# A change to a kernel

A Trainium2 kernel in raw Bass. Each change is traced through the code before it is run; then its result is given, and at the end why.

## The inputs

From the reference program:

~~~python
D_MODEL = 1024
BATCH = 1
SEQ = 512
DEPTH = 1
D_MIX = D_MODEL
N_GROUPS = 4
GROUP_W = D_MIX // N_GROUPS
A_HEADS = 4
A_QK_DIM = GROUP_W // A_HEADS // 2
A_V_DIM = 2 * A_QK_DIM
B_HEADS = 4
B_HEAD_DIM = GROUP_W // B_HEADS
MOBA_BLOCK = 256
MOBA_TOPK = 3
C_HEADS = 4
C_V_DIM = GROUP_W // C_HEADS
C_K_DIM = C_V_DIM // 2
GLA_RANK = 16
GLA_TAU = 16.0
GLA_CHUNK = 64
D_WIDTH = GROUP_W
D_BLOCKS = 4
D_BLOCK_DIM = D_WIDTH // D_BLOCKS
CONV_W = 4
LRU_C = 8.0
N_EXPERTS = 32
TOP_K = 4
D_FF = D_MODEL
SWIGLU_ALPHA = 1.702
SWIGLU_LIMIT = 7.0
MOE_BLOCK = 128
Q_BLOCK = 128
EPS = 1e-6
A_Q = A_HEADS * 2 * A_QK_DIM
A_K = A_HEADS * 2 * A_QK_DIM
A_V = A_HEADS * A_V_DIM
B_Q = GROUP_W
B_K = GROUP_W
B_V = GROUP_W
C_Q = C_HEADS * C_K_DIM
C_K = C_HEADS * C_K_DIM
C_V = C_HEADS * C_V_DIM
C_G = GLA_RANK
C_R = C_HEADS * C_V_DIM
D_X = D_WIDTH
D_G = D_WIDTH
D_IN = A_Q + A_K + A_V + B_Q + B_K + B_V + C_Q + C_K + C_V + C_G + C_R + D_X + D_G
DEPTH_2 = 2
NSA_HEADS = 8
N_SELECT = 16
def setup_inputs(seed=0):
    out = dict(first_inputs(seed))
    for name, value in second_inputs(seed + 1).items():
        if name != "x":
            out[name + "_2"] = value
    return out
def setup_inputs(seed=0):
    import zlib
    import numpy as np
    out = dict(_drawn_inputs(seed))
    spreads = {}
    factors = {'a_q_gain': 6.613,
     'a_k_gain': 6.739,
     'a_lam_q1': 2.844,
     'a_lam_k1': 4.531,
     'a_lam_q2': 200.0,
     'b_q_gain': 8.0,
     'b_k_gain': 8.0,
     'c_b_g': 6.244,
     'c_out_gain': 6.771,
     'd_b_a': 8.0,
     'd_b_x': 8.0,
     'router_b': 4.732,
     'exp_b_up': 8.0,
     'exp_b_down': 8.0,
     'cmp_pos_k_2': 7.894,
     'mla_q_norm_2': 8.0,
     'mla_kv_norm_2': 3.315,
     'nsa_out_norm_2': 4.198,
     'mla_out_norm_2': 4.234,
     'mlp_norm_2': 2.885}
    for name, (base, spread) in spreads.items():
        noise = np.random.default_rng([zlib.crc32(name.encode()), seed]).standard_normal(out[name].shape)
        drawn = base * np.exp(spread * noise) if base else spread * noise
        out[name] = __import__('jax').numpy.asarray(drawn.astype(out[name].dtype))
    for name, factor in factors.items():
        out[name] = (out[name] * factor).astype(out[name].dtype)
    return out
~~~

## The kernel

This version passes the check below. Parts that the changes do not touch are left out, as marked.

~~~python
import math
from contextlib import ExitStack, contextmanager
import numpy as np
import concourse.bass as bass
from concourse import mybir
F32 = mybir.dt.float32
BF16 = mybir.dt.bfloat16
F32R = mybir.dt.float32r
I32 = mybir.dt.int32
U32 = mybir.dt.uint32
ALU = mybir.AluOpType
ACT = mybir.ActivationFunctionType
X = mybir.AxisListType.X
P = 128
S = 512
NT = S // P
D = 1024
ND = D // P
EPS = 1e-6
NEG = -1e30
COL = 512
SLOTS = 3
SLOT = ND * COL
PIECES = 4
A_HEADS, A_DK, A_DV = 4, 32, 64
B_HEADS, B_DK = 4, 64
C_HEADS, C_DK, C_DV, C_RANK, C_TAU = 4, 32, 64, 16, 16.0
SUB = 16
NSUB = P // SUB
DECAY_CLAMP = 60.0
W_D = 256
CONV_W = 4
LAM_INIT = 0.8 - 0.6 * math.exp(-0.3 * 0)
NE, TOPK, FF = 32, 4, 1024
BR = 32
PARTS = P // BR
FEWEST = 2
MAXB = S * TOPK // BR + FEWEST * NE - TOPK
LISTS = MAXB + 2
NO_PLACE = PARTS * S * TOPK
ROW_OF = (PARTS * S - 1) | NO_PLACE
YCOLS = D // PARTS
ALPHA, LIMIT = 1.702, 7.0
OUT_A, OUT_B = 0, 768
OUT_V, CR = 1536, 1792
LAYERS = 2
# ... lines 47 to 52 stand in the diff
RQ, RKV, DR, DN, DV2 = 256, 128, 32, 64, 64
DQ = DN + DR
FF2 = 4096
class Job:
    def __init__(self, mm, m, n, evac, eng, chunk=None, finish=None, needs=None):
        self.mm, self.m, self.n, self.evac, self.eng, self.chunk = mm, m, n, evac, eng, chunk
        self.finish, self.needs = finish, needs
def tiles(n):
    return range(NT) if n % 2 else range(NT - 1, -1, -1)
class Step:
    def __init__(self, i, q, k, v, out, gate=None):
        self.i, self.q, self.k, self.v, self.out, self.gate = i, q, k, v, out, gate
class Chain:
    def __init__(self, engine, sem):
        self.engine, self.sem, self.n = engine, sem, 0
    def __call__(self, instruction):
        self.n += 1
        instruction.then_inc(self.sem, 1)
        self.engine.wait_ge(self.sem, self.n)
def host_constants():
    p = np.arange(P)
    tok = np.arange(S)
    f32 = np.float32
    out = {}
    out["ident"] = np.eye(P, dtype=f32)
    out["causal_wide"] = np.concatenate([np.zeros((P, S - P)), np.where(p[None, :] <= p[:, None], 0.0, NEG)], axis=1).astype(f32)
    out["upper_incl"] = (p[:, None] <= p[None, :]).astype(f32)
    out["upper_strict"] = (p[:, None] < p[None, :]).astype(f32)
    out["iota"] = np.tile(np.arange(P, dtype=f32), (P, 1))
    place = PARTS * (tok.reshape(NT, P).T[:, :, None] + S * np.arange(TOPK)) - NO_PLACE
    out["place_no"] = place.reshape(P, NT * TOPK).astype(f32)
    out["place_base"] = (NO_PLACE + p[:, None] // BR).astype(f32)
    out["block_row"] = np.tile(BR * np.arange(P, dtype=f32), (P, 1))
    out["part_sum"] = np.tile(np.eye(NE, dtype=f32), (PARTS, 1))
    n = np.arange(CPAD)
    seen = (n[None, :] * CS + CB - 1 <= tok[:, None]) & (n[None, :] < NCMP)
    seen = np.ascontiguousarray(seen.reshape(NT, P, CPAD).transpose(1, 0, 2))
    out["cmp_mask"] = seen.astype(f32)
    out["cmp_bias"] = np.where(seen, 0.0, NEG).astype(f32)
    for name, dim in (("a", DK2), ("b", DR)):
        inv = (1.0 / (np.float32(10000.0) ** (np.arange(0, dim, 2, dtype=f32) / np.float32(dim)))).astype(f32)
# ... lines 94 to 99 left out
def plan_chunks(a):
# ... lines 101 to 114 left out
    for l in range(LAYERS):
# ... lines 116 to 120 left out
        plan.append((("up", l), [
            (0, 2 * H2 * DQ, a["w_q_up_2"][l].rearrange("(k p) n -> p k n", p=P), H2 * DQ),
            (2 * H2 * DQ, H2 * (DN + DV2), a["w_kv_up_2"][l].rearrange("(k p) n -> p k n", p=P), H2 * (DN + DV2)),
# ... lines 124 to 168 left out
def split_gemm_stage(k, name, jobs, banks=8, last_key=None, norm=None, beside=None, ready=None, wave=1, turns=0, tails=None, halved=None, loads=None, gain=None, inner=None, split_ahead=False):
# ... lines 170 to 179 left out
    with ExitStack() as ctx:
# ... lines 181 to 209 left out
        def _(pe):
# ... lines 211 to 223 left out
            def in_halves(first, tail):
                half = S // 2
                for h in range(2):
                    tail.wait_tiles(pe, h * NT // 2 + NT // 2)
                    for n, job in enumerate(jobs[first:first + NT], first):
                        if h == 0 and n == first + 2:
                            tail.turn(pe, NT - 1)
# ... lines 231 to 386 left out
class NormTurn:
    def __init__(self, k, name, parts, dst, ctx, bank, room):
# ... lines 389 to 394 left out
        self.squared, self.rooted, self.inverted, self.spread = (
            nc.alloc_semaphore(f"{name}_{s}") for s in ("squared", "rooted", "inverted", "spread"))
        self.turned, self.whole, self.hi_made, self.lo_made = (
            nc.alloc_semaphore(f"{name}_{s}") for s in ("turned", "whole", "hi_made", "lo_made"))
# ... lines 399 to 433 left out
                mm = nc.tensor.matmul(self.bank[i * self.per + j][:, t * P:(t + 1) * P], self.parts[i][0][:, t, j * P:(j + 1) * P],
                                      self.diagonal[n], start=True, stop=True)
                if t == NT - 1:
                    mm.then_inc(self.turned, 1)
    def scalar_halves(self, act):
        nc = self.k.nc
        for j in range(ND):
            scale, shift = self.columns(j)
            act.wait_ge(self.turned, j + 1)
            if self.shifts:
                if j >= 2:
                    act.wait_ge(self.lo_made, j - 1)
                nc.scalar.activation(self.y[j % 2], self.bank[j][:], ACT.Identity, scale=scale, bias=shift).then_inc(self.whole, 1)
                nc.scalar.activation(self.dst.hi[:, j, :], self.bank[j][:], ACT.Identity, scale=scale, bias=shift).then_inc(self.hi_made, 1)
            else:
                nc.scalar.activation(self.dst.hi[:, j, :], self.bank[j][:], ACT.Copy, scale=scale).then_inc(self.hi_made, 1)
    def vector_halves(self, dve):
        nc = self.k.nc
        for j in range(ND):
            scale, _ = self.columns(j)
            hi = self.dst.hi[:, j, :].bitcast(F32)
            dve.wait_ge(self.hi_made, j + 1)
            if self.shifts:
                dve.wait_ge(self.whole, j + 1)
                nc.vector.tensor_tensor(self.dst.lo[:, j, :], self.y[j % 2], hi, ALU.subtract).then_inc(self.lo_made, 1)
            else:
                nc.vector.scalar_tensor_tensor(self.dst.lo[:, j, :], self.bank[j][:], scale, hi, ALU.mult, ALU.subtract).then_inc(self.lo_made, 1)
    def wait_block(self, pe, j):
        pe.wait_ge(self.lo_made, j + 1)
class RowSums:
    def __init__(self, k, l, out_taken):
        alloc = k.nc.alloc_semaphore
        self.k, self.out_taken = k, out_taken
        self.squared, self.rooted, self.inverted = (alloc(f"row_{s}{l}") for s in ("squared", "rooted", "inverted"))
    def sync(self, sp):
        pass
    def square(self, act, t, i, made):
        rows = self.k.rows
        act.wait_ge(self.out_taken, made)
        if rows.order.index((t, i)) >= 1:
            act.wait_ge(self.squared, rows.order.index((t, i)))
# ... lines 475 to 482 stand in the diff
        if n == STEPS - 2:
            act.wait_ge(self.squared, NT)
            rows.root(0).then_inc(self.rooted, 1)
    def vector(self, dve, n):
        if n == STEPS - 1:
            dve.wait_ge(self.rooted, 1)
            self.k.rows.invert(0).then_inc(self.inverted, 1)
            dve.wait_ge(self.inverted, 1)
            for t in range(NT):
                self.k.rows.spread(t, 0)
class Rows:
    def __init__(self, k, parts, room, small):
        self.k, self.parts = k, parts
        self.w = parts[0].shape[2]
        self.ss, self.rms, self.inv = (small[:, i, :].rearrange("p (i t) -> p i t", t=NT) for i in range(3))
        self.junk = room[:, 0, 0:self.w // 2].bitcast(BF16)
        self.diagonal = [[room[:, 1 + i, t * P:(t + 1) * P] for t in range(NT)] for i in range(2)]
        self.order = [(t, 0) for t in range(NT)] + [(t, 1) for t in tiles(H2 // 2 - 1)]
    def square(self, t, i):
        return self.k.nc.scalar.activation(self.junk, self.parts[i][:, t, :], ACT.Square, accum_out=self.ss[:, i, t:t + 1])
    def root(self, i):
        return self.k.nc.scalar.activation(self.rms[:, i, :], self.ss[:, i, :], ACT.Sqrt, bias=self.k.eps[:], scale=1.0 / self.w)
    def invert(self, i):
        return self.k.nc.vector.reciprocal(self.inv[:, i, :], self.rms[:, i, :])
    def spread(self, t, i):
        return self.k.nc.vector.tensor_scalar(self.diagonal[i][t], self.k.ident[:], self.inv[:, i, t:t + 1], None, ALU.mult)
class RowsTurn(NormTurn):
    def __init__(self, k, name, parts, dst, bank):
        self.k, self.parts, self.dst, self.bank, self.shifts = k, parts, dst, bank, False
        self.per = parts[0][0].shape[2] // P
        self.squared, self.rooted, self.inverted, self.made, self.turned, self.hi_made, self.lo_made = (
            k.nc.alloc_semaphore(f"{name}_{s}") for s in ("squared", "rooted", "inverted", "made", "turned", "hi_made", "lo_made"))
    def scalar_sums(self, act):
        rows = self.k.rows
        late = rows.order[NT + 2:]
        for n, (t, i) in enumerate(late):
            if n >= 1:
                act.wait_ge(self.squared, n)
            rows.square(t, i).then_inc(self.squared, 1)
        act.wait_ge(self.squared, len(late))
        rows.root(1).then_inc(self.rooted, 1)
    def vector_diagonals(self, dve):
# ... lines 525 to 528 left out
        for t in range(NT):
            rows.spread(t, 1).then_inc(self.made, 1)
    def tensor(self, pe):
        for j in range(ND):
            i, c = j // self.per, j % self.per
            for t in range(NT):
                if i == 1 and c == 0:
                    pe.wait_ge(self.made, t + 1)
# ... lines 537 to 539 left out
class TileNorm:
    def __init__(self, k, name, ctx, xn, dst, bank, evac_done=None, rank=None, first=None, halves_ahead=False, junk=None, x_loaded=None, gain_loaded=None):
        self.k, self.xn, self.dst, self.bank, self.evac_done, self.rank, self.first = k, xn, dst, bank, evac_done, rank, first
        self.halves_ahead, self.junk, self.x_loaded, self.gain_loaded = halves_ahead, junk, x_loaded, gain_loaded
        self.squared, self.rooted, self.inverted, self.scaled, self.turned, self.hi_made, self.lo_made = (
            k.nc.alloc_semaphore(f"{name}_{s}") for s in ("squared", "rooted", "inverted", "scaled", "turned", "hi_made", "lo_made"))
        self.ss, self.rms, self.inv = (ctx.enter_context(k.nc.sbuf_tensor(f"{name}_{s}", [P, NT], F32)) for s in ("ss", "rms", "inv"))
    def square(self, act, t):
        k, nc = self.k, self.k.nc
        if self.first is not None:
            act.wait_ge(self.evac_done["dve"], self.rank[self.first + t] + 1)
        if self.x_loaded:
            act.wait_ge(self.x_loaded[t], 16)
        if t >= 1:
            act.wait_ge(self.squared, t)
            if self.junk is None:
                act.wait_ge(self.turned, 2 * t)
        junk = self.xn[0] if self.junk is None else self.junk
        nc.scalar.activation(junk[:, 0:D // 2].bitcast(BF16), k.x[:, t, :], ACT.Square, accum_out=self.ss[:, t:t + 1]).then_inc(self.squared, 1)
        act.wait_ge(self.squared, t + 1)
        nc.scalar.activation(self.rms[:, t:t + 1], self.ss[:, t:t + 1], ACT.Sqrt, bias=k.eps[:], scale=1.0 / D).then_inc(self.rooted, 1)
# ... lines 561 to 571 left out
    def turn(self, pe, t):
        nc = self.k.nc
        pe.wait_ge(self.scaled, t + 1)
        if t >= 1:
            pe.wait_ge(self.lo_made, 2 * t)
        for j in range(ND):
            tr = nc.tensor.transpose(self.bank[2 * j // ND][:, j % (ND // 2) * P:(j % (ND // 2) + 1) * P],
                                     self.xn[t % len(self.xn)][:, j * P:(j + 1) * P], self.k.ident[:])
            if j % (ND // 2) == ND // 2 - 1:
                tr.then_inc(self.turned, 1)
# ... lines 582 to 596 left out
    def scalar_after(self, act, n):
        if self.first is not None and 0 <= n - self.first < NT:
            self.square(act, n - self.first)
# ... lines 600 to 615 left out
    def tensor_before(self, pe, n):
        if self.dst is None:
            return
        if self.first is None:
            if 1 <= n < NT:
                if n + 1 < NT:
                    self.turn(pe, n + 1)
# ... lines 623 to 625 left out
        if 0 <= t < NT - 1 or (t == NT - 1 and not self.halves_ahead):
            self.turn(pe, t)
        if not self.halves_ahead and 0 <= n - self.first - NT < NT:
            self.wait_tiles(pe, n - self.first - NT + 1)
    def tensor(self, pe):
        self.turn(pe, 0)
        self.turn(pe, 1)
    def scalar_sums(self, act):
        self.square(act, 0)
        self.square(act, 1)
# ... lines 636 to 638 left out
    def scalar_halves(self, act):
        self.hi(act, 0)
        self.hi(act, 1)
        self.square(act, 2)
        self.square(act, 3)
# ... lines 644 to 655 left out
class RawTurn(TileNorm):
# ... lines 657 to 662 left out
    def turn(self, pe, t):
        k = self.k
        pe.wait_ge(self.x_loaded[t], 16)
        if t >= 1:
            pe.wait_ge(self.lo_made, 2 * t)
        for j in range(ND):
            tr = k.nc.tensor.transpose(self.bank[2 * j // ND][:, j % (ND // 2) * P:(j % (ND // 2) + 1) * P], k.x[:, t, j * P:(j + 1) * P], k.ident[:])
            if j % (ND // 2) == ND // 2 - 1:
                tr.then_inc(self.turned, 1)
# ... lines 672 to 675 left out
    def scalar_halves(self, act):
        self.hi(act, 0)
        self.hi(act, 1)
        self.square(act, 0)
        self.square(act, 1)
        self.hi(act, 2)
        self.square(act, 2)
        self.square(act, 3)
# ... lines 684 to 693 left out
class SummedTurn(RawTurn):
# ... lines 695 to 709 left out
    def square(self, act, t):
        act.wait_ge(self.added, self.whole(t))
        super().square(act, t)
    def turn(self, pe, t):
        k = self.k
        pe.wait_ge(self.added, self.whole(t))
        if t >= 1:
            pe.wait_ge(self.lo_made, 2 * t)
        for j in range(ND):
            tr = k.nc.tensor.transpose(self.bank[2 * j // ND][:, j % (ND // 2) * P:(j % (ND // 2) + 1) * P], k.x[:, t, j * P:(j + 1) * P], k.ident[:])
            if j % (ND // 2) == ND // 2 - 1:
                tr.then_inc(self.turned, 1)
    def tensor(self, pe):
        self.turn(pe, 0)
# ... lines 724 to 726 left out
    def inner(self, pe, n, i):
        if n + 1 < NT and i == ND // 2:
            self.turn(pe, n + 1)
    def scalar_halves(self, act):
        self.hi(act, 0)
        self.square(act, 0)
        self.hi(act, 1)
        self.square(act, 1)
        self.hi(act, 2)
        self.square(act, 2)
        self.hi(act, 3)
        self.square(act, 3)
# ... lines 739 to 755 left out
def norm_rows_stage(k, name, src, dst, gain, shift, store, hT=None, spill=None):
    nc = k.nc
    with ExitStack() as ctx:
        squared, rooted, inverted, gained, made = (nc.alloc_semaphore(f"{name}_{s}") for s in ("squared", "rooted", "inverted", "gained", "made"))
# ... lines 760 to 765 left out
        def _(sp):
            if spill is not None:
                sp.dma_start(spill[0:S, :].rearrange("(t p) d -> p t d", p=P), src[:]).then_inc(spilled, 16)
            for t in range(NT):
                sp.wait_ge(made, t + 1)
# ... lines 771 to 786 left out
        def _(dve):
            def shifted(t):
                dve.wait_ge(gained, t + 1)
                nc.vector.tensor_tensor(dst[:, t, :], dst[:, t, :], shift, ALU.add).then_inc(made, 1)
# ... lines 791 to 793 left out
            for t in range(NT):
                nc.vector.scalar_tensor_tensor(dst[:, t, :], src[:, t, :], inv[:, t:t + 1], gain, ALU.mult,
                                               ALU.mult).then_inc(made if shift is None else gained, 1)
# ... lines 797 to 804 left out
        def _(pe):
            for t in range(NT if hT is not None else 0):
                pe.wait_ge(made, t + 1)
# ... lines 808 to 813 left out
def attention_stage(k, name, steps, last_key=None, beside=None):
    nc = k.nc
    maps, n_steps = 2, len(steps)
    with ExitStack() as ctx:
        def sem(s):
            return nc.alloc_semaphore(f"{name}_{s}")
        def sb(s, shape):
            return ctx.enter_context(nc.sbuf_tensor(f"{name}_{s}", shape, F32))
# ... lines 822 to 835 left out
        def keys(n):
            return P * (steps[n].i + 1)
# ... lines 838 to 841 left out
            if aside:
                aside.sync(sp)
        @block.tensor
        def _(pe):
            def scores(n):
                st, b, nk = steps[n], n % 2, keys(n)
                if n >= 2:
                    pe.wait_ge(bias_ready, maps * (n - 1))
                for m in range(maps):
                    mm = nc.tensor.matmul(sc[b][:, m, 0:nk], st.q[m], st.k[m][:, 0:nk], start=True, stop=True)
                mm.then_inc(scores_ready, 1)
            def turn(n):
                st, b = steps[n], n % 2
                for m in range(maps):
                    pe.wait_ge(exp_ready, maps * n + m + 1)
                    if n >= 1:
                        pe.wait_ge((taken_act, taken_dve)[m], n)
                    for j in range(st.i + 1):
                        t = nc.tensor.transpose(tr[m][:, j * P:(j + 1) * P], p[:, b, m, j * P:(j + 1) * P], k.ident[:])
                    t.then_inc(turned, 1)
            def values(n):
                st, b = steps[n], n % 2
                if n >= 2:
                    pe.wait_ge(out_taken, n - 1)
                pe.wait_ge(taken_act, n + 1)
                pe.wait_ge(taken_dve, n + 1)
                for j in range(st.i + 1):
                    for m in range(maps):
                        mm = nc.tensor.matmul(ov[b][m * 64:(m + 1) * 64, 2 * P:3 * P], st.v(m, j),
                                              pt[:, b, m, j * P:(j + 1) * P], start=(j == 0), stop=(j == st.i))
                mm.then_inc(values_ready, 1)
            def back(n):
                b = n % 2
                pe.wait_ge(lifted, n + 1)
                nc.tensor.transpose(ov[b][:, 0:P], heads[:, b, :], k.ident[:]).then_inc(backed, 1)
            scores(0)
            scores(1)
            if name == "mix":
                run_idle(k, tr[0], 8)
            turn(0)
# ... lines 882 to 891 stand in the diff
                run_idle(k, tr[0], 3)
        @block.scalar
        def _(act):
            def exps(n):
                b, nk = n % 2, keys(n)
                if n >= 4:
                    act.wait_ge(inverted, n - 3)
                for m in range(maps):
                    act.wait_ge(bias_ready, maps * n + m + 1)
                    nc.scalar.activation(p[:, b, m, 0:nk], p[:, b, m, 0:nk], ACT.Exp, bias=neg[:, b, m:m + 1], scale=-1.0,
                                         accum_out=total[:, n % 4, m:m + 1]).then_inc(exp_ready, 1)
            def take(n):
                b, nk = n % 2, keys(n)
                if n >= 2:
                    act.wait_ge(values_ready, n - 1)
                act.wait_ge(turned, maps * n + 1)
                nc.scalar.activation(pt[:, b, 0, 0:nk], tr[0][:, 0:nk], ACT.Copy).then_inc(taken_act, 1)
            def lift(n):
                b = n % 2
                act.wait_ge(values_ready, n + 1)
                if n >= 2:
                    act.wait_ge(backed, n - 1)
                nc.scalar.activation(heads[:, b, :], ov[b][:, 2 * P:3 * P], ACT.Copy).then_inc(lifted, 1)
            exps(0)
            take(0)
            exps(1)
            for n in range(n_steps):
                if n + 1 < n_steps:
                    take(n + 1)
                if n + 2 < n_steps:
                    exps(n + 2)
                lift(n)
                if aside:
                    aside.scalar(act, n)
        @block.vector
        def _(dve):
            chain = Chain(dve, step_dve)
            def maxima(n):
                b, nk = n % 2, keys(n)
                dve.wait_ge(scores_ready, n + 1)
# ... lines 932 to 945 left out
            def inverses(n):
                st, c = steps[n], n % 4
# ... lines 948 to 954 left out
            def output(n):
                dve.wait_ge(backed, n + 1)
                steps[n].out(chain, ov[n % 2][:, 0:maps * 64].rearrange("p (m d) -> p m d", m=maps), inv[:, n % 4, :]).then_inc(out_taken, 1)
# ... lines 958 to 960 left out
            for n in range(n_steps):
                if n + 2 < n_steps:
                    maxima(n + 2)
                if n + 1 < n_steps:
# ... lines 965 to 970 left out
            output(n_steps - 1)
class MixRest:
    def __init__(self, k, tok, mod_rows, mod_dram, lru_x, lru_a, c_rms, dxg, ctx, out_taken, made):
# ... lines 974 to 978 left out
        self.k, self.mod_rows, self.mod_dram, self.out_taken, self.made = k, mod_rows, mod_dram, out_taken, made
        self.v = tok[:, :, OUT_A:OUT_A + 256].rearrange("p t (h w) -> p t h w", w=A_DV)
        self.squared, self.summed, self.rooted, self.inverted = (nc.alloc_semaphore(f"head_norm_{s}") for s in ("squared", "summed", "rooted", "inverted"))
# ... lines 982 to 994 left out
    def scalar(self, act, n):
        nc = self.k.nc
        if n == self.made:
            act.wait_ge(self.out_taken, self.made)
            nc.scalar.activation(self.sq[:], self.v, ACT.Square).then_inc(self.squared, 1)
        if n == self.made + 1:
# ... lines 1001 to 1014 left out
    def vector(self, dve, n):
# ... lines 1016 to 1023 left out
        if n == self.made - 2:
# ... lines 1025 to 1027 left out
        if n == self.made + 1:
            dve.wait_ge(self.squared, 1)
            nc.vector.tensor_reduce(self.ss[:], self.sq[:], X, ALU.add).then_inc(self.summed, 1)
        if n == self.made + 2:
# ... lines 1032 to 1042 left out
def opening_stage(k, a, tok, glow, dxg):
# ... lines 1044 to 1049 left out
    with ExitStack() as ctx:
        def sb(s, shape):
            return ctx.enter_context(nc.sbuf_tensor(f"open_{s}", shape, F32))
        def sem(s):
            return nc.alloc_semaphore(f"open_{s}")
# ... lines 1055 to 1063 left out
        made, c_loaded, b_loaded, ident_loaded, x_loaded = sem("made"), sem("c_loaded"), sem("b_loaded"), sem("ident_loaded"), [sem(f"x_loaded{t}") for t in range(NT)]
# ... lines 1065 to 1069 left out
        turn = [ctx.enter_context(nc.psum_tensor(f"open_turn{b}", [P, D], F32)) for b in range(2)]
# ... lines 1071 to 1082 left out
        def _(pe):
            def turn_rows(t):
# ... lines 1085 to 1089 left out
                for j in range(ND):
                    tr = nc.tensor.transpose(turn[t % 2][:, j * P:(j + 1) * P], xn[:, t % 2, j * P:(j + 1) * P], k.ident[:])
                tr.then_inc(turned, 1)
            def modulate(n):
                wait_chunk(k, pe, ("ada", n))
                (w,) = chunk_view(k, ("ada", n))
                if n == 0:
                    pe.wait_ge(spread, 1)
                    pe.wait_ge(b_loaded, 16)
                    pe.wait_ge(made, 2)
# ... lines 1100 to 1121 left out
        def _(act):
# ... lines 1123 to 1127 left out
            for t in range(NT):
# ... lines 1129 to 1133 left out
                if t == 0:
                    act.wait_ge(made, 1)
                nc.scalar.activation(rms[:, t:t + 1], ss[:, t:t + 1], ACT.Sqrt, bias=k.eps[:], scale=1.0 / D).then_inc(rooted, 1)
            for t in range(NT):
                act.wait_ge(turned, t + 1)
                nc.scalar.activation(y[:, :, :, t * P:(t + 1) * P], turn[t % 2][:].rearrange("p (a b s) -> p a b s", b=2, s=P),
# ... lines 1140 to 1150 left out
        def _(dve):
            nc.vector.memset(k.eps[:], EPS).then_inc(made, 1)
            nc.vector.memset(k.ones[:], 1.0).then_inc(made, 1)
# ... lines 1154 to 1245 left out
def mixing_stage(k, a, tok, fm, glow, dxg, qk, mod_rows, lru_x, c_rms):
# ... lines 1247 to 1258 left out
    with ExitStack() as ctx:
        def sem(s):
            return nc.alloc_semaphore(f"mixing_{s}")
        def sb(s, shape, dt=F32):
            return ctx.enter_context(nc.sbuf_tensor(f"mixing_{s}", shape, dt))
# ... lines 1264 to 1270 left out
        att = sb("att", [P, 2, C_HEADS, P])
# ... lines 1272 to 1340 left out
        def _(pe):
# ... lines 1342 to 1380 left out
            def outputs(t):
# ... lines 1382 to 1394 left out
                for h in range(C_HEADS):
                    mm = nc.tensor.matmul(o[:, h * C_DV:(h + 1) * C_DV], att[:, t % 2, h, :],
# ... lines 1397 to 1408 left out
            def turn(n):
                c0 = heads[n // 2][0] + n % 2 * P
                pe.wait_ge(normed, n // 2 + 1)
                if n == 0:
                    pe.wait_ge(kt_taken, NT - 1)
                elif n == 1:
                    pe.wait_ge(updated, NT - 1)
                elif n < 4:
                    pe.wait_ge(masked, NT - 1 + n - 2)
                else:
                    pe.wait_ge(turn_taken[(n - 4) // 3], n - 3 if n < 7 else 1)
                for t in range(NT):
                    tr = nc.tensor.transpose(turn_bank[n % 4][:, tile(t)], tok[:, t, c0:c0 + P], k.ident[:])
                tr.then_inc(turned, 1)
# ... lines 1423 to 1452 left out
            for n in range(8):
                turn(n)
        @block.scalar
        def _(act):
# ... lines 1457 to 1460 left out
            def square(i):
                if i >= 2:
                    act.wait_ge(summed, i - 1)
                nc.scalar.activation(square_view(i), head_view(i), ACT.Square).then_inc(squared, 1)
# ... lines 1465 to 1486 left out
            square(0)
            square(1)
# ... lines 1489 to 1504 left out
            square(2)
            raise_tile(1)
            square(3)
# ... lines 1508 to 1541 left out
        def _(dve):
# ... lines 1543 to 1566 left out
            def mask(t):
# ... lines 1568 to 1570 left out
                nc.vector.tensor_tensor(att[:, t % 2].rearrange("p h (n s) -> p h n s", s=SUB),
# ... lines 1572 to 1703 left out
def part1(k, a, mod_dram, h2_dram, x_dram):
    nc = k.nc
    narrow = [P, 2, 2, ND * NARROW]
    with ExitStack() as ctx:
# ... lines 1708 to 1714 left out
        with cleared_semaphores(nc):
# ... lines 1716 to 1720 left out
            with nc.sbuf_tensor("qk1", [P, 8, S], F32) as qk, nc.sbuf_tensor("lru_x", [P, 2, S], F32) as lru_x, \
# ... lines 1722 to 1740 left out
                diffs = [diff_step(h, i) for h in range(A_HEADS) for i in tiles(h)]
                mobas = [moba_step(g, i) for g in range(2) for i in tiles(g)]
                steps = []
                for n in range(5):
                    steps += [diffs[2 * n], mobas[n], diffs[2 * n + 1]]
                steps += diffs[10:] + mobas[5:]
                attention_stage(k, "mix", steps, beside=lambda ctx, out_taken: MixRest(k, tok, mod_rows, mod_dram, lru_x, (fm[:, 0, :], glow[:]), c_rms, dxg, ctx, out_taken, 5 * 3 + 6))
# ... lines 1748 to 1796 left out
class Routing:
    first = 0
    def __init__(self, k, ctx, at, job_bank, bank, evac_done, rank, final, h2_dram, x_dram):
        self.k, self.bank, self.evac_done, self.rank, self.final, self.h2_dram, self.x_dram = k, bank, evac_done, rank, final, h2_dram, x_dram
        nc = k.nc
        def sem(s):
            return nc.alloc_semaphore(f"route_{s}")
        def sb(s, shape, dt=F32):
            return ctx.enter_context(nc.sbuf_tensor(f"route_{s}", shape, dt))
# ... lines 1806 to 1849 left out
    def square(self, act, t):
        k, nc = self.k, self.k.nc
        act.wait_ge(self.evac_done["dve"], self.rank[self.final[t]] + 1)
        act.dma_start(self.x_dram[t * P:(t + 1) * P, :], k.x[:, t, :]).then_inc(self.spilled[t], 16)
        nc.scalar.activation(self.xn[:, t, 0:D // 2].bitcast(BF16), k.x[:, t, :], ACT.Square, accum_out=self.ss[:, t:t + 1]).then_inc(self.squared, 1)
        act.wait_ge(self.squared, t + 1)
        nc.scalar.activation(self.rms[:, t:t + 1], self.ss[:, t:t + 1], ACT.Sqrt, bias=k.eps[:], scale=1.0 / D).then_inc(self.rooted, 1)
# ... lines 1857 to 1871 left out
    def scalar_after(self, act, n):
        k, nc = self.k, self.k.nc
        if n in self.final[0:2]:
            t = self.final.index(n)
            self.square(act, t)
# ... lines 1877 to 1879 left out
        if n == self.final[2]:
            self.square(act, 2)
# ... lines 1882 to 1887 left out
        if n == self.final[3]:
            self.take_part(act, 2)
            self.square(act, 3)
# ... lines 1891 to 1998 left out
    def turn(self, pe, t):
        pe.wait_ge(self.evac_done["dve"], self.rank[self.final[t]] + 1)
        if t == 0:
            pe.wait_ge(self.weighed, 2)
        if t >= 1:
            pe.wait_ge(self.taken_act, t)
            pe.wait_ge(self.taken_dve, t)
        for j in range(ND):
            tr = self.k.nc.tensor.transpose(self.turn_bank[2 * j // ND][:, j % (ND // 2) * P:(j % (ND // 2) + 1) * P], self.k.x[:, t, j * P:(j + 1) * P], self.k.ident[:])
            if j % (ND // 2) == ND // 2 - 1:
                tr.then_inc(self.turned, 1)
# ... lines 2010 to 2049 left out
    def tensor_before(self, pe, n):
# ... lines 2051 to 2055 left out
        if n == self.final[2]:
            self.turn(pe, 0)
        if n == self.final[2] + 1:
            self.part_logits(pe, 0)
            self.turn(pe, 1)
        if n == self.final[3]:
            self.sum_logits(pe, 0)
            self.part_logits(pe, 1)
            self.turn(pe, 2)
    def tensor_end(self, pe):
        self.sum_logits(pe, 1)
        self.part_logits(pe, 2)
        self.turn(pe, 3)
# ... lines 2069 to 2096 left out
def expert_stage(k, a, h2_dram, x_dram):
# ... lines 2098 to 2100 left out
    with ExitStack() as ctx:
        def sem(s):
            return nc.alloc_semaphore(f"moe_{s}")
        def sb(s, shape, dt=F32):
            return ctx.enter_context(nc.sbuf_tensor(f"moe_{s}", shape, dt))
        def ps(s):
            return ctx.enter_context(nc.psum_tensor(f"moe_{s}", [P, COL], F32))
# ... lines 2108 to 2188 left out
        def _(pool):
# ... lines 2190 to 2195 left out
            def scatter(b, copies, made):
                nc.gpsimd.tensor_copy(place[:], k.row_place[:, bass.ds(b, 1)]).then_inc(indexed, 1)
                pool.wait_ge(indexed, copies)
                pool.wait_ge(y_ready, made)
# ... lines 2200 to 2372 left out
class Rotation:
    def __init__(self, k, l, tok, o, gates, pos, ctx, evac_done, first=0, before=None):
        self.k, self.l, self.tok, self.o, self.gates, self.pos, self.evac_done = k, l, tok, o, gates, pos, evac_done
        self.first, self.before = first, before or {"act": 0, "dve": 0}
# ... lines 2377 to 2379 left out
        self.summed, self.rooted, self.inverted, self.normed = (nc.alloc_semaphore(f"rot{l}_{s}") for s in ("summed", "rooted", "inverted", "normed"))
        self.pos_loaded = k.pos_loaded
        self.r = k.gain_row[:, 0:H2 * DK2]
# ... lines 2383 to 2418 left out
    def turn(self, dve, v, r, cos, sin, dst=None):
        ops, shape, half = self.k.nc.vector, list(v.shape), v.shape[-1] // 2
        if self.rounds:
            dve.wait_ge(self.added, self.rounds)
        ops.tensor_tensor(r[..., 0:half], v[..., half:], sin[..., 0:half].to_broadcast(shape[:-1] + [half]), ALU.mult).then_inc(self.turned, 1)
        ops.tensor_tensor(r[..., half:], v[..., 0:half], sin[..., half:].to_broadcast(shape[:-1] + [half]), ALU.mult).then_inc(self.turned, 1)
        dve.wait_ge(self.turned, 3 * self.rounds + 2)
        ops.tensor_tensor(v, v, cos.to_broadcast(shape), ALU.mult).then_inc(self.turned, 1)
        self.rounds += 1
        dve.wait_ge(self.turned, 3 * self.rounds)
        if dst is None:
            ops.tensor_tensor(v, v, r, ALU.add).then_inc(self.added, 1)
        else:
            ops.tensor_tensor(dst, v.rearrange("p (g r) w -> p r g w", g=G2), r.rearrange("p (g r) w -> p r g w", g=G2), ALU.add).then_inc(self.added, 1)
    def vector(self, dve, n):
        nc, k, n = self.k.nc, self.k, n - self.first
        if n == 9:
# ... lines 2436 to 2441 left out
            self.turn(dve, kr, self.r[:, 0:NT * DR].rearrange("p (t w) -> p t w", w=DR), k.cos_b[:], k.sin_b[:])
        if n == 11:
# ... lines 2444 to 2446 left out
            for t in range(NT):
                q = self.tok[:, t, 0:H2 * DK2].rearrange("p (n w) -> p n w", w=DK2)
                self.turn(dve, q, self.r[:].rearrange("p (n w) -> p n w", w=DK2), k.cos_a[:, t].unsqueeze(1), k.sin_a[:, t].unsqueeze(1),
                          self.o[:, t, :].rearrange("p (r g w) -> p r g w", r=R2, w=DK2))
        if n in (13, 14):
            dve.wait_ge(self.evac_done["act"], self.before["act"] + n // 2 + 1)
            dve.wait_ge(self.evac_done["dve"], self.before["dve"] + 7)
            for t in {13: (0, 1), 14: (2,)}[n]:
                kk = self.tok[:, t, KC:KC + 512].rearrange("p (c x) -> p c x", c=2)[:, :, 0:P].rearrange("p c (n w) -> p c n w", w=DK2)
                self.turn(dve, kk, self.r[:, 0:256].rearrange("p (c n w) -> p c n w", c=2, w=DK2), k.cos_a[:, t].unsqueeze(1).unsqueeze(1),
# ... lines 2457 to 2475 left out
def project2_stage(k, l, tok, o, gates, pos, x_dram):
    nc = k.nc
    inverted = nc.alloc_semaphore(f"in2_inverted{l}")
# ... lines 2479 to 2498 left out
def prepare_stage(k, l, tok, o, gates, pos, qT, ksT, mqT, mkT, mv):
# ... lines 2500 to 2506 left out
    with ExitStack() as ctx:
        def sb(s, shape):
            return ctx.enter_context(nc.sbuf_tensor(f"prep{l}_{s}", shape, F32))
        def sem(s):
            return nc.alloc_semaphore(f"prep{l}_{s}")
        lat = sb("lat", [P, 3, S])
        pair = [sb(f"pair_{kv}", [P, S]) for kv in "kv"]
        x = [sb(f"x_{kv}", [P, CB // 2, G2 * CPAD]) for kv in "kv"]
        hid, hidT = sb("hid", [P, CHID]), sb("hidT", [P, 2, G2 * CPAD])
        hid4 = sb("hid4", [P, 2, G2, R2, CPAD])
        w2k, w2v = sb("w2k", [P, 2, 2, DK2]), sb("w2v", [P, 2, DK2])
        kcmp, vbd = sb("kcmp", [P, CPAD]), sb("vbd", [P, G2, 256])
        s = [sb(f"s{g}", [P, NT, R2, CPAD]) for g in range(G2)]
        top, inv = sb("top", [P, G2, NT, R2]), sb("inv", [P, G2, NT, R2])
        pT = sb("pT", [P, G2, S])
        rot = sb("rot", [P, NT, H2, DR])
# ... lines 2523 to 2531 left out
        activated, hid_turned, spread, made, kcmp_made, vbd_made = (
            sem(t) for t in ("activated", "hid_turned", "spread", "made", "kcmp_made", "vbd_made"))
# ... lines 2534 to 2541 left out
        wv = wkv[:, 0, H2 * DN:]
        block = ctx.enter_context(nc.Block())
        SCALE, MSCALE = DK2 ** -0.5, DQ ** -0.5
        UPQ = [(t, c0, c1) for t in range(NT) for c0, c1 in ((0, COL), (COL, H2 * DQ))]
        ups = [("q", *j) for j in UPQ] + [("v", t) for t in range(NT)] + [("k", h) for h in range(0, H2, 2)]
# ... lines 2547 to 2559 left out
        def _(pe):
            def turn(out, src):
                for t in range(NT):
                    tr = nc.tensor.transpose(out[:src[t].shape[-1], t * P:(t + 1) * P], src[t], k.ident[:])
                return tr
# ... lines 2565 to 2580 left out
            for i, c0 in enumerate((CQ, CQ + P, CKV)):
                turn(bank[i], columns_of(tok, c0, P)).then_inc(lat_turned, 1)
            for r in range(R2):
                turn(bank[4 + r], columns_of(o, r * P, P)).then_inc(q_turned, 1)
            turn(bank[3], columns_of(tok, KW, P)).then_inc(ks_turned, 1)
            pe.wait_ge(lat_act, 1)
            turn(bank[0], columns_of(tok, VC, P)).then_inc(kc_turned, 1)
            pe.wait_ge(lat_dve, 1)
            pe.wait_ge(key_added, 1)
            turn(bank[1], columns_of(tok, KC, P)).then_inc(kc_turned, 1)
            pe.wait_ge(lat_act, 2)
            turn(bank[2], columns_of(tok, KS, P)).then_inc(ks_turned, 1)
# ... lines 2593 to 2596 left out
            turn(bank[3], columns_of(tok, KR - DN, DQ)).then_inc(kr_turned, 1)
# ... lines 2598 to 2620 left out
            mm.then_inc(made, 1)
            for g in range(G2):
# ... lines 2623 to 2625 left out
                mm.then_inc(made, 1)
# ... lines 2627 to 2629 left out
            pe.wait_ge(vbd_made, R2)
            for t in range(NT):
                for r in range(R2):
                    for g, sc in enumerate((bank[2], bank[0])):
                        mm = nc.tensor.matmul(sc[:, (t * R2 + r) * CPAD:(t * R2 + r + 1) * CPAD], qT[64 * g:64 * g + 64, r, t * P:(t + 1) * P],
# ... lines 2635 to 2637 left out
            for h in range(H2):
# ... lines 2639 to 2642 left out
                turn(bank[4 + h % 4], columns_of(tok, h * DQ, DQ)).then_inc(mq_turned, 1)
            pe.wait_ge(kr_spread, H2)
            pe.wait_ge(vbd_made, 2 * R2)
# ... lines 2646 to 2650 left out
            pe.wait_ge(mq_taken, H2)
# ... lines 2652 to 2665 left out
        def _(act):
# ... lines 2667 to 2683 left out
            for h in range(H2):
# ... lines 2685 to 2690 left out
            act.wait_ge(made, 1)
# ... lines 2692 to 2712 left out
        def _(dve):
# ... lines 2714 to 2719 left out
            def pair_up(i, b, turns):
                dve.wait_ge(kc_turned, turns)
                for g in range(G2):
                    for parity in range(2):
                        nc.vector.tensor_copy(pair[i][64 * parity:64 * parity + 64, g * 256:(g + 1) * 256],
                                              b[64 * g:64 * g + 64, :].rearrange("p (n a) -> p n a", a=2)[:, :, parity]).then_inc(paired, 1)
            def place(i, pairs):
                dve.wait_ge(paired, pairs)
                for late in range(2):
                    n = G2 * CPAD - late
                    nc.vector.tensor_tensor(x[i][:, late * half:(late + 1) * half, 0:n],
                                            pair[i][:, late * half:].rearrange("p (n u) -> p u n", u=half),
# ... lines 2732 to 2755 left out
            q = tok[:, :, 0:H2 * DQ].rearrange("p t (n w) -> p t n w", w=DQ)[:, :, :, DN:]
            c, sn = (v[:].unsqueeze(2).to_broadcast([P, NT, H2, DR]) for v in (k.cos_b, k.sin_b))
# ... lines 2758 to 2771 left out
            for g in range(G2):
                for m in range(2):
                    nc.vector.tensor_copy(hid4[:, m, g], turned_hid[:, m, 1, g * CPAD:(g + 1) * CPAD].unsqueeze(1).to_broadcast([P, R2, CPAD])).then_inc(spread, 1)
            take_up(13)
            dve.wait_ge(zeroed, 3)
            for g in range(G2):
                dve.wait_ge(made, 2 + g)
                for r in range(R2):
# ... lines 2780 to 2782 left out
            shape = [P, NT, R2, CPAD]
# ... lines 2784 to 2789 left out
                nc.vector.tensor_tensor(s[g][:], s[g][:], top[:, g].unsqueeze(3).to_broadcast(shape), ALU.subtract).then_inc(shifted, 1)
            for g in range(G2):
                dve.wait_ge(raised, g + 1)
                nc.vector.tensor_tensor(s[g][:], s[g][:], k.cmp_mask[:].unsqueeze(2).to_broadcast(shape), ALU.mult).then_inc(weighed, 1)
            for g in range(G2):
                dve.wait_ge(weighed, g + 1)
                chain(nc.vector.tensor_reduce(inv[:, g], s[g][:], X, ALU.add))
            chain(nc.vector.tensor_scalar(inv[:], inv[:], 1e-30, None, ALU.max))
            chain(nc.vector.reciprocal(inv[:], inv[:]))
            for g in range(G2):
                chain(nc.vector.tensor_tensor(inv[:, g], inv[:, g], gates[:, :, g * R2:(g + 1) * R2, 0], ALU.mult))
            for b in range(2 * G2):
                g, ts = b // 2, slice(b % 2 * 2, b % 2 * 2 + 2)
                dve.wait_ge(valued, b + 1)
                nc.vector.tensor_tensor(o[:, ts, g * 256:(g + 1) * 256].rearrange("p t (r d) -> p t r d", d=DK2),
                                        ov[:, b].rearrange("p t (r d) -> p t r d", d=DK2),
                                        inv[:, g, ts].unsqueeze(3).to_broadcast([P, 2, R2, DK2]), ALU.mult)
def latent_stages(k, l, tok, o, gates, pos):
    nc = k.nc
    OUT = H2 * DQ
    with ExitStack() as ctx:
        def sb(s, shape):
            return ctx.enter_context(nc.sbuf_tensor(f"lat{l}_{s}", shape, F32))
        qT, ksT, mv = sb("qT", [P, R2, S]), sb("ksT", [P, 2, S]), sb("v", [P, NT, H2 * DV2])
        mqT, mkT = sb("mqT", [DQ, H2, S]), sb("mkT", [DQ, H2, S])
        k.causal, k.causal_loaded = sb("causal", [P, S]), nc.alloc_semaphore(f"causal_loaded2_{l}")
        prepare_stage(k, l, tok, o, gates, pos, qT, ksT, mqT, mkT, mv)
        def sparse_step(branch, r, i):
            v0 = (VS, VW)[branch]
            part = [slice(64 * g, 64 * g + 64) for g in range(G2)]
            def out(chain, psum, inv):
                for m in range(2):
                    dst = o[:, i, (m * R2 + r) * DK2:(m * R2 + r + 1) * DK2]
                    last = nc.vector.scalar_tensor_tensor(dst, psum[:, m], inv[:, m:m + 1], dst, ALU.mult, ALU.add)
                return last
            return Step(i=i, q=[qT[part[m], r, i * P:(i + 1) * P] for m in range(2)],
                        k=[ksT[part[m], branch, :] for m in range(2)],
                        v=lambda m, j: tok[:, j, v0 + m * DK2:v0 + (m + 1) * DK2], out=out,
                        gate=gates[:, i, r:H2:R2, 1 + branch])
        def latent_step(pair, i):
            return Step(i=i, q=[mqT[:, 2 * pair + m, i * P:(i + 1) * P] for m in range(2)],
# ... lines 2831 to 2838 stand in the diff
    quarter = FF2 // 4 // P
    jobs = []
    def hidden(f, w, cols, key):
        r = relu[:, f % 2, :]
        def evac(e, chain, psum):
            chain(nc.scalar.activation(r, psum, ACT.Relu))
            return nc.scalar.activation(u.hi[:, f, :], r, ACT.Square)
        def finish(chain):
            chain(nc.vector.tensor_tensor(r, r, r, ALU.mult))
            return nc.vector.tensor_tensor(u.lo[:, f, :], r, u.hi[:, f, :].bitcast(F32), ALU.subtract)
        mm = [(w[:, j, cols], k.hT[:, j, :]) for j in range(ND)]
        jobs.append(Job(mm, P, S, evac, "act", key, finish=finish))
    for q in range(4):
        first = made + len(jobs)
        for c in range(2):
            key = ("ff1", l, 2 * q + c)
            w = split_chunk(k, key)
            for i in range(4):
                hidden(4 * c + i, w, slice(i * P, (i + 1) * P), key)
        for n in range(2):
            key = ("ff2", l, n, q)
            w = split_chunk(k, key)
            for t in range(NT):
                mm = [(u[:, f, t * P:(t + 1) * P], w[:, f, :]) for f in range(quarter)]
                jobs.append(Job(mm, P, COL, residual(k, t, n), "dve", key, needs=[first + f for f in range(quarter)]))
    return jobs
def feed_stage(k, l, tok, o, gates, pos, u, relu, out):
    nc = k.nc
    next_l = l + 1 if l + 1 < LAYERS else None
    jobs = out_jobs(k, [("out2", l, n) for n in range(2)], COL)
    mixed = len(jobs)
    jobs += mlp_jobs(k, l, u, relu, mixed)
    fed = len(jobs)
    if next_l is not None:
        jobs += project2_jobs(k, next_l, tok)
        k.pos_loaded = nc.alloc_semaphore(f"pos_loaded{next_l}")
    gain_loaded, stored = nc.alloc_semaphore(f"gain_loaded{l}"), nc.alloc_semaphore(f"out_stored{l}")
    xn = [relu[:].rearrange("p a s -> p (a s)")]
    ob = tok[:, :, H2 * DQ:H2 * DQ + 512]
    def loads(sp, behind, aside):
        sp.dma_start(k.gain_row[:], row(k.a["mlp_norm_2"][l])).then_inc(gain_loaded, 16)
# ... lines 2880 to 2900 left out
def part2(k, a, x_dram, out):
    nc = k.nc
    with ExitStack() as ctx:
        def sb(s, shape):
            return ctx.enter_context(nc.sbuf_tensor(s, shape, F32))
        gates, pos = sb("gates2", [P, NT, H2, 3]), sb("cmp_pos", [P, 2, CB // 2])
# ... lines 2907 to 2914 left out
        k.rows = Rows(k, [o, tok[:, :, H2 * DQ:H2 * DQ + 512]], tok[:, 0:3, 0:S], small)
# ... lines 2916 to 2926 left out
class Program:
# ... lines 2928 to 2940 left out
    def sb(self, name, shape, dt=F32):
        return self.ctx.enter_context(self.nc.sbuf_tensor(name, shape, dt))
# ... lines 2943 to 3047 left out
def keys_then_values(w):
    heads = w.reshape(*w.shape[:2], H2, DN + DV2)
# ... lines 3050 to 3062 left out
~~~

## The check

Each version is built for the chip and then run in the instruction-level simulator with its race detector on. The run must end, and the outputs must be finite and agree with the reference within bounds. A version can fail by a data race, a semaphore race, a deadlock, NaN or inf, wrong values, a read of memory that it has not written, or a refusal by the build. The simulator fills memory that was never written with NaN and refuses most reads of bytes that still belong to an earlier tile.

## Change 1, to the kernel above

~~~diff
--- before.py
+++ after.py
@@ -47,6 +47,7 @@
 H2, G2, R2, DK2 = 8, 2, 4, 64
 SPARSE = 2 * R2 * NT
 STEPS = SPARSE + H2 // 2 * NT
+MIXED = NT
 CB, CS, CHID = 32, 16, 256
 NCMP = S // CS - 1
 CPAD = 32
@@ -475,8 +476,9 @@
         rows.square(t, i).then_inc(self.squared, 1)
     def scalar(self, act, n):
         k, rows = self.k, self.k.rows
-        if SPARSE + 2 <= n < SPARSE + 2 + NT:
-            self.square(act, n - SPARSE - 2, 0, SPARSE)
+        made = SPARSE + MIXED
+        if made + 2 <= n < made + 2 + NT:
+            self.square(act, n - made - 2, 0, made)
         if STEPS - 2 <= n < STEPS:
             t, i = rows.order[NT + n - (STEPS - 2)]
             self.square(act, t, i, n - 1)
@@ -882,10 +884,10 @@
             for n in range(n_steps):
                 if n + 2 < n_steps:
                     scores(n + 2)
+                if n + 1 < n_steps:
+                    turn(n + 1)
                 if n >= 1:
                     back(n - 1)
-                if n + 1 < n_steps:
-                    turn(n + 1)
                 values(n)
             back(n_steps - 1)
             if name == "mix":
@@ -2831,8 +2833,12 @@
                         k=[mkT[:, 2 * pair + m, :] for m in range(2)],
                         v=lambda m, j: mv[:, j, (2 * pair + m) * DV2:(2 * pair + m + 1) * DV2],
                         out=both_heads(k, tok[:, i, OUT + 2 * pair * DV2:OUT + 2 * (pair + 1) * DV2]))
-        attention_stage(k, f"att{l}", [sparse_step(br, r, i) for br in range(2) for r in range(R2) for i in tiles(r)] +
-                        [latent_step(pair, i) for pair in range(H2 // 2) for i in tiles(pair)],
+        sparse = [sparse_step(br, r, i) for br in range(2) for r in range(R2) for i in tiles(r)]
+        latent = [latent_step(pair, i) for pair in range(H2 // 2) for i in tiles(pair)]
+        steps = []
+        for n in range(MIXED):
+            steps += sparse[8 * n:8 * n + 4] + [latent[n]] + sparse[8 * n + 4:8 * n + 8]
+        attention_stage(k, f"att{l}", steps + latent[MIXED:],
                         beside=lambda ctx, out_taken: RowSums(k, l, out_taken))
 def mlp_jobs(k, l, u, relu, made):
     nc = k.nc
~~~

### Trace

1. The diff by hunk.
 - Hunk 1 adds `MIXED = NT`, which is 4.
 - Hunk 2 moves the `RowSums.scalar` window for part 0 from `SPARSE + 2` to `made + 2`, with `made = SPARSE + MIXED`. It touches semaphores `out_taken` and `squared`, the `junk` bytes in `tok`, and `o`.
 - Hunk 3 swaps `back(n - 1)` and `turn(n + 1)` on TensorE. It touches banks `tr[m]` and `ov[b]`, and semaphores `turned` and `backed`. It applies to the "mix" call as well.
 - Hunk 4 reorders the step list: four latent steps go among the 32 sparse ones. It touches `tok`, `o`, `mqT`, `mkT`, `mv` and `gates`.

2. List arithmetic. SPARSE = 2·4·4 = 32 and STEPS = 32 + 4·4 = 48. For n = 0 the loop adds sparse[0:4], latent[0], sparse[4:8], so latent[0] is step 4. Then latent[1] is step 13, latent[2] step 22 and latent[3] step 31. The last trip adds sparse[24:28], latent[3], sparse[28:32], ending at step 35. `latent[MIXED:]` holds 12 entries, steps 36 to 47. The total is 48, with nothing lost or doubled.

3. Does `RowSums` square `o` before its last write? At n = 38, `self.square(act, 0, 0, 36)` waits for `out_taken` >= 36. That is the outputs of steps 0 to 35, so every sparse write to `o` is done. n = 39, 40, 41 take t = 1, 2, 3. The left-alone old window (34 to 37, waiting for 32) would have been too early, and the hunk moves it.

4. Part 1 sums. n = 46 takes `order[4]` = (0, 1) and waits for `out_taken` >= 45; n = 47 takes (1, 1) and waits for 46. The last pair is latent[12:16], still steps 44 to 47, in the order of `tiles(3)`: 0, 1, 2, 3. Tile 0 is complete after step 44 (count 45), tile 1 after step 45 (count 46). Pairs 0 to 2 are earlier. The chain on `squared` uses order indices 0 to 5 and all the squares still come in that order, so each wait is met by one history only. `root(0)` at n = 46 follows its wait for four squares.

5. Can the wait at n = 38 hang ScalarE? It stands after `lift(38)`. Output 35 needs `backed` >= 36, which is `back(35)`, issued in TensorE trip 36. Trip 36 needs from ScalarE only takes and exps up to 37 or so and lifts up to 35, all before this wait. No cycle.

6. Hunk 3, deadlock. TensorE trip n is now scores(n+2), turn(n+1), back(n-1), values(n). `turn(n+1)` waits for `exp_ready` up to 2(n+1)+2 and for `taken_act`, `taken_dve` >= n+1.
 - Trip n = 1: turn(2) needs exps(2), which ScalarE issues in its trip 0 before lift(0), and take(1), also in trip 0. take(1) needs turn(1), from TensorE trip 0. Neither needs back(0).
 - Trip n = 20: exps(21) and take(20) stand in ScalarE trip 19, before lift(19). exps(21) needs `inverted` >= 18, an old step. lift(18), before them, needs `backed` >= 17, from back(16).
 - Last trip n = 47: no turn, and the order equals the old one.
 The VectorE side is partly left out (lines 965 to 970). Its output(n-1) needs back(n-1). If that output stands before take(n+1), the take is needed only by values(n+1) and turn(n+2), both after back(n-1). If it stands after, the take needs turn(n+1), which is now earlier. If bias n+2 follows output(n-1), scores(n+2) does not need it: it waits for 2(n+1), the biases of steps up to n. VectorE's trip n-1 work, which turn(n+1) needs, depends at most on back(n-2), of TensorE trip n-1. Each placement closes.

7. Hunk 3, memory. Could back(n-1) now meet a reader in `ov[(n-1)%2]`? The bank's reader output(n-3) is over, since values(n-1) waited for `out_taken` >= n-2. lift(n-1) is over by `pe.wait_ge(lifted, n)`. turn(n+1) writes only `tr[m]`, whose readers of step n are covered by `taken_act` and `taken_dve`. `heads[b]` is rewritten by lift(n+1) only after `backed` >= n. No printed wait on `turned` stands in for a missing wait on `backed`. Consumers name the semaphore they need.

8. For "mix", `run_idle(k, tr[0], 8)` remains before turn(0), and `MixRest` waits on counts of `out_taken`, whose meaning does not change. Nothing printed there depends on the swapped pair.

9. Latent steps early: are their operands there? `prepare_stage` has its own Block and builds `mqT`, `mkT`, `mv` before attention's stage starts, so step 4 reads finished data. `q` has 96 rows for latent and 64 for sparse. Could row tiles meet in one bank? The Trainium skill's PSUM page says different row tiles must not write one bank at once. scores(n) reuses `sc[b]` only after `bias_ready` >= 2(n-1), that is after step n-2's scores were consumed. Both kinds give full 128-row score tiles.

10. The gate is an attribute of each `Step`: `gates[...]` for sparse, None for latent. `inverses(n)` reads `st = steps[n]` per step; its body is left out, but the passing list already contains both kinds through the same function. The alternation needs only the same per-step choice.

11. The riskiest write: latent output goes to `tok[:, i, OUT + 2 * pair * DV2 : ...]`, with OUT = 8·96 = 768, while later sparse steps still read `tok[:, j, v0 + ...]` at VS and VW. The mixed latents are latent[0:4], all of pair 0 (tiles 3, 2, 1, 0). They write columns 768 to 895 only. Do VS or VW cover these? Their values are left out.
 - VS and VW must lie outside 0:768, because `prepare_stage` fills `tok[:, :, 0:H2*DQ]` with the latent queries.
 - The query occupies 0:512. `Rotation` takes `tok[:, t, KC:KC + 512]` as two groups of 256 and rotates the first 128 of each, so keys are at KC and KC+256 with a value block after each.
 - With KC = 512, directly after the queries, 768 to 895 is a key block, already transposed into `ksT`; the first live value block begins at 896.
 KC itself is not printed, so this is an inference, though a consistent one: `MIXED = NT` admits exactly the one pair that fits in such a block.

12. Pair 1 and above start at step 36. output(36) waits for `backed` >= 37, and back(36) is issued after values(36). TensorE matmuls complete in program order by the Trainium skill's TensorE page, so values(35), the last sparse read of VS or VW, is finished before those columns are overwritten.

13. `o` is read and added to twice per address, once per branch. Branch 1 comes 18 steps later than branch 0 (16 sparse and two latent), with the `backed` / `out_taken` round trips between, so the read-after-write on VectorE is ordered. `junk` and the diagonals sit in `tok[:, 0:3, 0:512]`, below 768 and unread during attention.

14. Weighing. Counts, semaphores and bank reuse close on printed lines. The riskiest access is pair 0's write to columns 768 to 895 beside the live sparse values. What closes it is `steps += sparse[8 * n:8 * n + 4] + [latent[n]] + ...` with MIXED = 4, which restricts the early writes to that block, together with the inferred column layout. If the inference failed, a race or wrong values would come first. The forecast is a pass.

Verdict before the run: it passes the check (chance of passing: 87 in 100).

### Result

The version passed the check.

## Why change 1 passed

A near version failed with a data race:

~~~text
RaceCondition: Single-core race (core 0)
WRITE(tok2_9547) without proper synchronization with prior op READ(tok2_9547) which is PE instruction #8858, but this WRITE is only synchronized with PE instructions through #8857.
Prior Instruction I-11210 :  PE Matmult wait:S[att0_taken_dve]>=15 out=[dt.float32@att0_o0_set+256:[[512, 64], [1, 128]]] in=[dt.float32@att0_pt_set:[[2048, 128], [1, 128]], dt.float32@tok2_9547_set+896:[[6880, 128], [1, 64]]] start_tensor_calc=True stop_tensor_calc=False tile_size=(128, 64) tile_position=(0, 0) 
[cut]
~~~

From that version to this one:

~~~diff
--- before.py
+++ after.py
@@ -48,5 +48,5 @@
 SPARSE = 2 * R2 * NT
 STEPS = SPARSE + H2 // 2 * NT
-MIXED = H2 // 4 * NT
+MIXED = NT
 CB, CS, CHID = 32, 16, 256
 NCMP = S // CS - 1
@@ -2838,6 +2838,6 @@
         steps = []
         for n in range(MIXED):
-            steps += [sparse[2 * n], latent[n], sparse[2 * n + 1]]
-        attention_stage(k, f"att{l}", steps + sparse[2 * MIXED:] + latent[MIXED:],
+            steps += sparse[8 * n:8 * n + 4] + [latent[n]] + sparse[8 * n + 4:8 * n + 8]
+        attention_stage(k, f"att{l}", steps + latent[MIXED:],
                         beside=lambda ctx, out_taken: RowSums(k, l, out_taken))
 def mlp_jobs(k, l, u, relu, made):
~~~

The weak point is early latent output overwriting values that sparse steps still read. `latent_step` writes `tok[:, i, OUT + 2 * pair * DV2:OUT + 2 * (pair + 1) * DV2]`, with `OUT = H2 * DQ` = 768. Pair 0 takes columns 768 to 895 and pair 1 takes 896 to 1023.

The near version had `MIXED = H2 // 4 * NT` = 8, so pair 1 also ran among the sparse steps. Its latent[4] was step 13, writing tile 0. The message's read is at `tok2_9547_set+896`, 64 wide, waiting for `att0_taken_dve` >= 15, which is `values(14)` at j = 0. That step is sparse[9], of branch 0, so VS is 896. The writer is likely `output(13)`. It waits on `back(13)`, which TensorE issues just before `values(14)`, matching "only synchronized with PE instructions through #8857". Had it been ordered, later branch 0 steps would still have read overwritten values (not run).

`MIXED = NT` keeps only pair 0 early. Pair 1 then starts at step 36, after sparse[31] at step 35, and `output(36)` follows `values(35)` through `back(36)`. The deciding rule, that a write must be ordered behind every earlier read of the same bytes, is the message's. TensorE's program-order completion comes from the Trainium skill's TensorE page.

On a chip. No chip run of this version is shown, and a pass in the simulator leaves that open.

The trace in hindsight. The forecast was right. Step 11 decided it: it put the first live value block at 896, and the message's `+896` confirms that for VS. Step 12 gave the order for pair 1.

Step 9 is false for the sparse kind in "Both kinds give full 128-row score tiles": row tiles follow the operand rows, 64 for sparse; 128 is the output's partition count.

Step 11 rested on a guess for KC, and VW is still unprinted; the pass supports only that pair 0's columns do not disturb it in the simulator. Step 6 rested partly on left-out VectorE lines and step 10 on the left-out body of `inverses`. The pass settles both doubts for the simulator, and no second fault was named.

To carry over. When steps that write into a shared buffer are moved ahead of steps that read it, list the columns each moved step writes and the last read of those columns, and bound how many may move by that overlap.
